# A change to a kernel

A Trainium2 kernel in raw Bass. Each change is traced through the code before it is run; then its result is given, and at the end why.

## The inputs

From the reference program:

~~~python
D_MODEL = 2048
BATCH = 1
SEQ = 256
DEPTH = 1
D_MIX = D_MODEL
D_ATTN = D_MIX // 2
D_SSM = D_MIX - D_ATTN
HEAD_DIM = 64
N_Q_HEADS = D_ATTN // HEAD_DIM
N_KV_HEADS = 2
Q_PER_KV = N_Q_HEADS // N_KV_HEADS
D_KV = N_KV_HEADS * HEAD_DIM
WINDOW = 128
BLOCK = 128
NUM_BUCKETS = 32
MAX_DISTANCE = 128
SSM_GROUP = 16
N_SSM_GROUPS = D_SSM // SSM_GROUP
SSM_STATE = 64
DT_MIN = 0.001
DT_MAX = 0.1
N_EXPERT_GROUPS = 4
EXPERTS_PER_GROUP = 8
TOP_K = 2
D_FF_EXPERT = 512
D_IN_PROJ = D_ATTN + 2 * D_KV + D_SSM
EPS = 1e-6
NEG_INF = -1e30
kernel_name = "hymba_swa_s5_hiermoe_block"
_drawn_inputs = setup_inputs
def setup_inputs(seed: int = 0) -> dict:
    key = jax.random.key(seed)
    ks = jax.random.split(key, 32)
    f32 = jnp.float32
    nrm = lambda k, shape, scale: jax.random.normal(k, shape, f32) * scale
    L = DEPTH
    G, P, HG = N_SSM_GROUPS, SSM_STATE, SSM_GROUP
    NG, E, F = N_EXPERT_GROUPS, EXPERTS_PER_GROUP, D_FF_EXPERT
    lam_im = (jnp.pi * jnp.arange(P, dtype=f32))[None, None, :] + nrm(ks[6], (L, G, P), 0.01)
    log_dt = jax.random.uniform(ks[7], (L, G), f32, math.log(DT_MIN), math.log(DT_MAX))
    return {
        "x": nrm(ks[0], (BATCH, SEQ, D_MODEL), 1.0),
        "rel_bias_table": nrm(ks[1], (NUM_BUCKETS, N_Q_HEADS), 0.5),
        "g_norm_mix": 1.0 + nrm(ks[2], (L, D_MODEL), 0.02),
        "w_in": nrm(ks[3], (L, D_MODEL, D_IN_PROJ), D_MODEL ** -0.5),
        "attn_sinks": nrm(ks[4], (L, N_Q_HEADS), 0.5),
        "lam_re": -0.5 + nrm(ks[5], (L, G, P), 0.01),
        "lam_im": lam_im,
        "log_dt": log_dt,
        "ssm_b_re": nrm(ks[8], (L, G, P, HG), (2.0 * HG) ** -0.5),
        "ssm_b_im": nrm(ks[9], (L, G, P, HG), (2.0 * HG) ** -0.5),
        "ssm_c_re": nrm(ks[10], (L, G, HG, P), (2.0 * P) ** -0.5),
        "ssm_c_im": nrm(ks[11], (L, G, HG, P), (2.0 * P) ** -0.5),
        "ssm_d": nrm(ks[12], (L, G, HG), 1.0),
        "w_glu": nrm(ks[13], (L, D_SSM, D_SSM), D_SSM ** -0.5),
        "b_glu": nrm(ks[14], (L, D_SSM), 0.02),
        "g_attn_out": 1.0 + nrm(ks[15], (L, D_ATTN), 0.02),
        "g_ssm_out": 1.0 + nrm(ks[16], (L, D_SSM), 0.02),
        "w_out": nrm(ks[17], (L, D_MIX, D_MODEL), D_MIX ** -0.5),
        "g_norm_ffn": 1.0 + nrm(ks[18], (L, D_MODEL), 0.02),
        "w_router_group": nrm(ks[19], (L, D_MODEL, NG), D_MODEL ** -0.5),
        "b_router_group": nrm(ks[20], (L, NG), 0.01),
        "w_router_expert": nrm(ks[21], (L, NG, D_MODEL, E), D_MODEL ** -0.5),
        "b_router_expert": nrm(ks[22], (L, NG, E), 0.01),
        "w_gate": nrm(ks[23], (L, NG, E, D_MODEL, F), D_MODEL ** -0.5),
        "w_up": nrm(ks[24], (L, NG, E, D_MODEL, F), D_MODEL ** -0.5),
        "w_down": nrm(ks[25], (L, NG, E, F, D_MODEL), F ** -0.5),
        "g_final": 1.0 + nrm(ks[26], (D_MODEL,), 0.02),
    }
def setup_inputs(seed=0):
    import zlib
    import numpy as np
    out = dict(_drawn_inputs(seed))
    spreads = {}
    factors = {'attn_sinks': 3.529,
     'lam_re': 8.0,
     'b_glu': 6.556,
     'g_attn_out': 4.316,
     'g_ssm_out': 4.005,
     'g_norm_ffn': 3.786,
     'b_router_group': 4.876,
     'b_router_expert': 7.642,
     'g_final': 2.902}
    for name, (base, spread) in spreads.items():
        noise = np.random.default_rng([zlib.crc32(name.encode()), seed]).standard_normal(out[name].shape)
        drawn = base * np.exp(spread * noise) if base else spread * noise
        out[name] = __import__('jax').numpy.asarray(drawn.astype(out[name].dtype))
    for name, factor in factors.items():
        out[name] = (out[name] * factor).astype(out[name].dtype)
    return out
~~~

## The kernel

This version passes the check below. Parts that the changes do not touch are left out, as marked.

~~~python
from contextlib import ExitStack
import concourse.bass as bass
from concourse import mybir
F32 = mybir.dt.float32
I32 = mybir.dt.int32
ALU = mybir.AluOpType
ACT = mybir.ActivationFunctionType
AX = mybir.AxisListType.X
P = 128
D, T, TB = 2048, 256, 2
DC = D // P
NH, HD = 16, 64
W = 128
G, SC, NS = 64, 16, 64
NPAIR = G // 2
Q = 4
NCH = T // Q
HP = NPAIR // 2
NE, NG, EG, FF = 32, 4, 8, 512
SLOTS = 2 * T
CAP = 64
XMAX = SLOTS // CAP
PADDED = SLOTS + CAP
RING, SLOT = 6, 4096
PRE = 2
N_WIN, N_GLU, N_OUT = 9, 2, 8
NPRE = N_WIN + N_GLU + N_OUT
EPS = 1e-6
NEG = -1e30
PI = 3.14159265358979
MAGIC = 12582912.0
TWO_PI_HI = 6.28125
TWO_PI_LO = 2 * PI - TWO_PI_HI
def bcast(ap, axis, n):
    v = ap.unsqueeze(axis)
    shape = list(v.shape)
    shape[axis] = n
    return v.broadcast_to(shape)
class Count:
    def __init__(self, sem):
        self.sem, self.n = sem, 0
    def inc(self, ins, by=1):
        self.n += by
        ins.then_inc(self.sem, by)
        return self.n
def hymba_block(nc, a, out):
    with ExitStack() as ctx:
        def sem(name):
            return ctx.enter_context(nc.semaphore(name))
        arena = ctx.enter_context(nc.sbuf_tensor("arena", [P, RING * SLOT + 2 * 9216 + 2 * 4096], F32))
        psum = ctx.enter_context(nc.psum_tensor("psum", [P, 8, 512], F32))
        skew = nc.dram_tensor("bias_skew", [NH, P, 384], F32, kind="Internal")
        def view(start, shape):
            n = 1
            for s in shape:
                n *= s
            v = arena[:, start:start + n]
            if len(shape) > 1:
                names = ["a", "b", "c", "d"][:len(shape)]
                v = v.rearrange(f"p ({' '.join(names)}) -> p {' '.join(names)}",
                                **dict(zip(names[1:], shape[1:])))
            return v
        def small(name, shape, dt=F32):
            return ctx.enter_context(nc.sbuf_tensor(name, [P] + shape, dt))
        ssm_params = ctx.enter_context(nc.sbuf_tensor("ssm_params", [P, 42 * NPAIR], F32))
# ... lines 66 to 75 left out
        bias = view(C0, [NH, 2 * W])
        scores = [view(C0 + 4096 + 768 * k, [2, 3 * W]) for k in range(3)]
        attnT = view(C0 + 6400, [8, T])
        kk = view(C0 + 8448, [2, T])
        vv = view(C0 + 8960, [TB, 2 * HD])
        bbar_r = view(C0 + 9216, [NPAIR, 2 * SC])
        bbar_i = view(C0 + 10240, [NPAIR, 2 * SC])
        craw_r = view(C0 + 11264, [NPAIR, SC])
        craw_i = view(C0 + 11776, [NPAIR, SC])
# ... lines 85 to 92 left out
        attn_rs = view(C0 + 4096, [T])
        M0 = RING * SLOT
        u4 = view(M0, [NPAIR, NCH])
        BP = (M0 + 2048, BP1)
# ... lines 97 to 102 left out
        cp_r = view(M0 + 10240, [HP, Q, 2 * SC])
        cp_i = view(M0 + 12288, [HP, Q, 2 * SC])
        toep = view(M0 + 14336, [HP, Q, 2 * SC])
# ... lines 106 to 116 left out
        uT = view(R1, [8, T])
        qT = view(R1 + 2048, [8, T])
        R2 = R1 + 4096
        hT = view(R2, [DC, T])
        mixT = view(R2, [DC, T])
# ... lines 122 to 133 left out
        sgate = view(M0 + 4096, [8, T])
        ysq = view(M0 + 6144, [8, T])
        attn_sq = view(M0 + 8192, [8, T])
        ssm = view(R2 + 2048, [8, T])
        ssm_rs = view(M0 + 10240, [T])
        ident, ones = small("ident", [P]), small("ones", [P])
        g_mix, g_ffn = small("g_mix", [DC]), small("g_ffn", [DC])
        g_attn, g_ssm = small("g_attn", [8]), small("g_ssm", [8])
        d_skip, b_glu = small("d_skip", [8]), small("b_glu", [8])
        sinks, b_rt = small("sinks", [NH]), small("b_rt", [NG + NE])
        lam_r, lam_i, dt = param(NPAIR), param(NPAIR), param(NPAIR)
        pw_r, pw_i = param(Q + 1, NPAIR), param(Q + 1, NPAIR)
# ... lines 146 to 153 left out
        consumed = sem("ring_consumed")
# ... lines 155 to 163 left out
        proj_out = sem("proj_out")
# ... lines 165 to 169 left out
        bp_ready, cp_ready = sem("bp_ready"), sem("cp_ready")
        bt_t, bt_out = sem("bt_t"), sem("bt_out")
        toep_zero, toep_mm, toep_out = sem("toep_zero"), sem("toep_mm"), sem("toep_out")
        v_mm, v_read = sem("v_mm"), sem("v_read")
        w_ready, y_mm, y_out = sem("w_ready"), sem("y_mm"), sem("y_out")
        sc_mm, sc_read, sc_ready = sem("sc_mm"), sem("sc_read"), sem("sc_ready")
        probs = sem("probs")
        normed, pt_t, pt_out, pv_mm, pv_out = (sem(n) for n in ("normed", "pt_t", "pt_out", "pv_mm", "pv_out"))
        asq_ready, asq_mm, asq_rt, attn_out = (sem(n) for n in ("asq_ready", "asq_mm", "asq_rt", "attn_out"))
        gelu_in, gelu_out = sem("gelu_in"), sem("gelu_out")
        glu_mm, glu_sig, ssq_ready, ssq_mm, ssq_rt, ssm_out = (sem(n) for n in (
            "glu_mm", "glu_sig", "ssq_ready", "ssq_mm", "ssq_rt", "ssm_out"))
        x1_out, x1_sq, x1_rt, h2_ready = (sem(n) for n in (
            "x1_out", "x1_sq", "x1_rt", "h2_ready"))
# ... lines 184 to 197 left out
        itab = ctx.enter_context(nc.sbuf_tensor("itab", [P, 80], I32))
# ... lines 199 to 228 left out
        block = ctx.enter_context(nc.Block())
        def glu_rows(k):
            return a["w_glu"].rearrange("(c p) n -> p c n", p=P)[:, :, 512 * k:512 * (k + 1)]
        W_IN_COLS = [1280 + 256 * k for k in range(4)] + [1024] + [256 * k for k in range(4)]
        def slot3(k, chunks):
            return ring[k].rearrange("p (c n) -> p c n", c=chunks)
        GATE_A, UP_A, GATE_B, UP_B, DOWN_A, DOWN_B = range(6)
# ... lines 236 to 296 left out
        def _(pool):
            me = Count(pool_self)
            def link(ins):
                pool.wait_ge(pool_self, me.inc(ins))
# ... lines 301 to 323 left out
                    pool.tensor_copy(u4v[32 * s:32 * s + 32, q], uTs[32 * q:32 * q + 32, s]).then_inc(u4_ready, 1)
            pool.wait_ge(u4_ready, 8)
            for half in range(2):
                pool.wait_ge(cp_ready, half + 1)
                pool.memset(toep[:], 0.0).then_inc(toep_zero, 1)
            pool.wait_ge(consumed, NPRE)
            link(pool.memset(tri[:, :], 1.0))
            pool.affine_select(out=tri[:, :], in_=tri[:, :], compare_op=ALU.is_gt, fill=0.0, base=0,
# ... lines 332 to 359 left out
        def _(sc):
            nc_s = nc.scalar
            me = Count(act)
            def link(ins):
                sc.wait_ge(act, me.inc(ins))
# ... lines 365 to 403 left out
            def kv_piece():
                sc.wait_ge(consumed, 5)
                for half in range(2):
                    for g in range(2):
                        link(nc_s.copy(kk[64 * half:64 * half + 64, g, :], psum[64 * g:64 * g + 64, 0, 0:T]))
                nc_s.copy(vv[:, :, :], psum[:, 0, T:2 * T].rearrange("p (a b) -> p a b", a=2)).then_inc(proj_out, 1)
            def transposed_b(half):
                if half == 1:
                    sc.wait_ge(w_ready, 1)
                for k in range(8):
                    sc.wait_ge(bt_t, 8 * half + k + 1)
                    dst = (bt_r if k % 2 == 0 else bt_i)[:, 4 * (k // 2):4 * (k // 2) + 4, :]
                    nc_s.copy(dst, psum[:, 2 + k % 4, :].rearrange("p (a b) -> p a b", a=4)).then_inc(bt_out, 1)
            def toeplitz(half):
                sc.wait_ge(toep_zero, half + 1)
                sc.wait_ge(toep_mm, half + 1)
                tv = toep.rearrange("p (k i) t c -> p i k t c", i=4)
                for i in range(4):
                    src = psum[32 * i:32 * i + 32, 6, :].rearrange("p (k t c) -> p k t c", k=4, t=Q)
                    for s in range(Q):
                        nc_s.copy(tv[32 * s:32 * s + 32, i, :, s:Q, :].rearrange("p k t c -> p k (t c)"),
                                  src[:, :, 0:Q - s, :].rearrange("p k t c -> p k (t c)")).then_inc(toep_out, 1)
            def q_pieces(n0, n1):
                for n in range(n0, n1):
                    sc.wait_ge(consumed, n + 1)
                    c = 2 * (n - 5)
                    nc_s.mul(qT[:, c:c + 2, :], psum[:, n % 2, :].rearrange("p (a b) -> p a b", a=2), HD ** -0.5).then_inc(proj_out, 1)
            def ssm_outputs(half):
                sc.wait_ge(y_mm, half + 1)
                src = psum[:, 6:8, :].rearrange("p b (c q t) -> p q (b c) t", q=4, t=NCH)
                for q in range(4):
                    for t in range(Q):
                        dst = ssm[32 * q:32 * q + 32, 4 * half:4 * half + 4, :].rearrange("p c (t s) -> p s c t", s=Q)[:, t]
                        nc_s.copy(dst, src[32 * t:32 * t + 32, q]).then_inc(y_out, 1)
            def exps(b):
                sc.wait_ge(sc_ready, b + 1)
                s2, m2, a2, e2 = scores[b % 3], mxs[b % 2], sums[b % 2], esink[b % 2]
                for h in range(2):
                    nc_s.activation(s2[:, h, 0:W], s2[:, h, 0:W], ACT.Exp, bias=m2[:, h, 0:1], accum_out=a2[:, h, 0:1]).then_inc(probs, 1)
                    nc_s.activation(s2[:, h, W:3 * W], s2[:, h, W:3 * W], ACT.Exp, bias=m2[:, h, 1:2], accum_out=a2[:, h, 1:2]).then_inc(probs, 1)
                nc_s.activation(e2[:, :, :], e2[:, :, :], ACT.Exp).then_inc(probs, 1)
            def probs_back(b):
                for h in range(2):
                    sc.wait_ge(pt_t, 2 * b + h + 1)
                    nc_s.copy(scores[b % 3][:, h, :], psum[:, 6 + h, 0:3 * W]).then_inc(pt_out, 1)
            def attn_rows(b):
                sc.wait_ge(pv_mm, b + 1)
                nc_s.copy(attnT[:, b, :], psum[:, b % 2, 0:T]).then_inc(pv_out, 1)
            def gelu(half):
                sc.wait_ge(gelu_in, half + 1)
                ys = ssm[:, 4 * half:4 * half + 4, :]
                nc_s.activation(ys, ys, ACT.Gelu_apprx_tanh).then_inc(gelu_out, 1)
            transposed_b(0)
            toeplitz(0)
            kv_piece()
            q_pieces(5, 9)
            transposed_b(1)
            ssm_outputs(0)
            for b in range(10):
                if b < 8:
                    exps(b)
                if 1 <= b < 9:
                    probs_back(b - 1)
                if b >= 2:
                    attn_rows(b - 2)
            gelu(0)
            toeplitz(1)
            sc.wait_ge(asq_mm, 2)
            nc_s.activation(attn_rs[:, :], attn_rs[:, :], ACT.Sqrt).then_inc(asq_rt, 1)
            ssm_outputs(1)
            gelu(1)
            for c in range(8):
                sc.wait_ge(glu_mm, c + 1)
                nc_s.activation(sgate[:, c, :], psum[:, c % 2, 0:T], ACT.Sigmoid, bias=b_glu[:, c:c + 1]).then_inc(glu_sig, 1)
            sc.wait_ge(ssq_mm, 2)
            nc_s.activation(ssm_rs[:, :], ssm_rs[:, :], ACT.Sqrt).then_inc(ssq_rt, 1)
            sc.wait_ge(ssm_out, 8)
            sc.dma_start(wr[:, :, :], a["w_router"]).then_inc(router_in, 16)
            for k in range(N_OUT):
# ... lines 483 to 520 left out
        def _(v):
            me = Count(dve)
            nv = nc.vector
            def link(ins):
                v.wait_ge(dve, me.inc(ins))
            TT, TS, STT = nv.tensor_tensor, nv.tensor_scalar, nv.scalar_tensor_tensor
# ... lines 527 to 599 left out
            def input_matrix(half):
                js = slice(HP * half, HP * half + HP)
                for g in range(2):
                    ps, cols = slice(64 * g, 64 * g + 64), slice(SC * g, SC * g + SC)
                    def steps(m):
                        return bcast(m, 2, Q)
                    def chans(m):
                        return bcast(m[ps, :, js].rearrange("p k j -> p j k"), 3, SC)
                    br, bi = steps(bbar_r[ps, js, cols]), steps(bbar_i[ps, js, cols])
                    tmp = (cp_i[ps, :, :, cols] if half == 0 else spare[ps])
                    o_r, o_i = bp_r[half][ps, :, :, cols], bp_i[half][ps, :, :, cols]
                    link(TT(tmp, bi, chans(rev_i), ALU.mult))
                    link(TT(o_r, br, chans(rev_r), ALU.mult))
                    link(TT(o_r, o_r, tmp, ALU.subtract))
                    link(TT(tmp, br, chans(rev_i), ALU.mult))
                    link(TT(o_i, bi, chans(rev_r), ALU.mult))
                    last = TT(o_i, o_i, tmp, ALU.add)
                    last.then_inc(bp_ready, 1)
            def output_matrix(half):
                js = slice(HP * half, HP * half + HP)
                if half == 1:
                    v.wait_ge(y_mm, 1)
                for g in range(2):
                    ps, cols = slice(64 * g, 64 * g + 64), slice(SC * g, SC * g + SC)
                    cr, ci = bcast(craw_r[ps, js], 2, Q), bcast(craw_i[ps, js], 2, Q)
                    pr = bcast(pw_r[ps, 0:Q, js].rearrange("p k j -> p j k"), 3, SC)
                    pi = bcast(pw_i[ps, 0:Q, js].rearrange("p k j -> p j k"), 3, SC)
                    tmp, o_r, o_i = toep[ps, :, :, cols], cp_r[ps, :, :, cols], cp_i[ps, :, :, cols]
                    link(TT(tmp, ci, pi, ALU.mult))
                    link(TT(o_r, cr, pr, ALU.mult))
                    link(TT(o_r, o_r, tmp, ALU.subtract))
                    link(TT(tmp, ci, pr, ALU.mult))
                    link(TT(o_i, cr, pi, ALU.mult))
                    if g == 0:
                        link(STT(o_i, o_i, -1.0, tmp, ALU.mult, ALU.subtract))
                    else:
                        STT(o_i, o_i, -1.0, tmp, ALU.mult, ALU.subtract).then_inc(cp_ready, 1)
            def turn_tables(half):
                js = slice(HP * half, HP * half + HP)
                if half == 0:
                    v.wait_ge(bp_ready, 4)
                else:
                    v.wait_ge(w_ready, 1)
                link(nv.memset(cos_t[:, :, 0:1], 1.0))
                link(nv.memset(sin_t[:, :, 0:1], 0.0))
                for k in range(6):
                    n = 1 << k
                    er, ei = bcast(e_r[:, k, js], 2, n), bcast(e_i[:, k, js], 2, n)
                    c0, s0 = cos_t[:, :, 0:n], sin_t[:, :, 0:n]
                    c1_, s1_ = cos_t[:, :, n:2 * n], sin_t[:, :, n:2 * n]
                    link(TT(turn_a[:, :, 0:n], s0, ei, ALU.mult))
                    link(TT(turn_b[:, :, 0:n], c0, ei, ALU.mult))
                    link(TT(c1_, c0, er, ALU.mult))
                    link(TT(s1_, s0, er, ALU.mult))
                    link(TT(c1_, c1_, turn_a[:, :, 0:n], ALU.subtract))
                    link(TT(s1_, s1_, turn_b[:, :, 0:n], ALU.add))
            def scan(half):
                js = slice(HP * half, HP * half + HP)
                zr0, zi0, ta0, tb0 = z_r[half], z_i[half], tmp_a[half], tmp_b[half]
                v.wait_ge(v_mm, half + 1)
                link(nv.memset(zr0[:, :, 0:1], 0.0))
                link(nv.memset(zi0[:, :, 0:1], 0.0))
                vr = psum[:, 2:4, :].rearrange("p b (j c) -> p (b j) c", c=NCH)[:, :, 0:NCH - 1]
                vi = psum[:, 4:6, :].rearrange("p b (j c) -> p (b j) c", c=NCH)[:, :, 0:NCH - 1]
                co, si = cos_t[:, :, 1:NCH], sin_t[:, :, 1:NCH]
                zr, zi, ta, tb = (m[:, :, 1:NCH] for m in (zr0, zi0, ta0, tb0))
                link(TT(zr, vr, co, ALU.mult))
                link(TT(ta, vi, si, ALU.mult))
                link(TT(zi, vi, co, ALU.mult))
                TT(tb, vr, si, ALU.mult).then_inc(v_read, 1)
                v.wait_ge(v_read, half + 1)
                link(TT(zr, zr, ta, ALU.add))
                link(TT(zi, zi, tb, ALU.subtract))
                link(nv.memset(decay[:, :, 0:1], 0.0))
                link(nv.tensor_copy(decay[:, :, 1:NCH], bcast(mag[:, js], 2, NCH - 1)))
                flat = lambda m: m.rearrange("p j c -> p (j c)")
                link(nv.tensor_tensor_scan(flat(ta0), flat(decay), flat(zr0), 0.0, ALU.mult, ALU.add))
                link(nv.tensor_tensor_scan(flat(tb0), flat(decay), flat(zi0), 0.0, ALU.mult, ALU.add))
                link(TT(zr0, ta0, cos_t, ALU.mult))
                link(TT(decay, tb0, sin_t, ALU.mult))
                link(TT(zr0, zr0, decay, ALU.subtract))
                link(TT(zi0, ta0, sin_t, ALU.mult))
                link(TT(decay, tb0, cos_t, ALU.mult))
                TT(zi0, zi0, decay, ALU.add).then_inc(w_ready, 1)
            def maxima(b):
                v.wait_ge(sc_mm, b + 1)
                if b == 0:
                    v.wait_ge(bias_in, 64)
                if b >= 3:
                    v.wait_ge(pv_mm, b - 2)
                hs2 = slice(2 * b, 2 * b + 2)
                bank, s2, m2 = psum[:, 2 + 2 * (b % 2):4 + 2 * (b % 2), :], scores[b % 3], mxs[b % 2]
                link(TT(s2[:, :, 0:W], bank[:, :, 0:W], bias[:, hs2, W:2 * W], ALU.add))
                TT(s2[:, :, W:3 * W], bank[:, :, W:3 * W], bias[:, hs2, :], ALU.add).then_inc(sc_read, 1)
                v.wait_ge(sc_read, b + 1)
                link(nv.tensor_reduce(m2[:, :, 0], s2[:, :, 0:W], AX, ALU.max))
                link(nv.tensor_reduce(m2[:, :, 1], s2[:, :, W:3 * W], AX, ALU.max))
                sk = bcast(sinks[:, hs2], 2, 2)
                link(TT(m2[:, :, :], m2[:, :, :], sk, ALU.max))
                link(TT(esink[b % 2][:, :, :], sk, m2[:, :, :], ALU.subtract))
                TS(m2[:, :, :], m2[:, :, :], -1.0, None, ALU.mult).then_inc(sc_ready, 1)
            def normalise(b):
                s2, a2, r2 = scores[b % 3], sums[b % 2], recs[b % 2]
                v.wait_ge(probs, 5 * (b + 1))
                link(TT(a2[:, :, :], a2[:, :, :], esink[b % 2][:, :, :], ALU.add))
                link(nv.reciprocal(r2[:, :, :], a2[:, :, :]))
                for h in range(2):
                    TS(s2[:, h, 0:W], s2[:, h, 0:W], r2[:, h, 0:1], None, ALU.mult).then_inc(normed, 1)
                    TS(s2[:, h, W:3 * W], s2[:, h, W:3 * W], r2[:, h, 1:2], None, ALU.mult).then_inc(normed, 1)
            def skip(half):
                v.wait_ge(y_out, 16 * (half + 1))
                for c in range(4 * half, 4 * half + 4):
                    ins = STT(ssm[:, c, :], uT[:, c, :], d_skip[:, c:c + 1], ssm[:, c, :], ALU.mult, ALU.add)
                    if c % 4 < 3:
                        link(ins)
                    else:
                        ins.then_inc(gelu_in, 1)
            spare = view(M0 + 16384, [HP, Q, SC])
            input_matrix(0)
            output_matrix(0)
            input_matrix(1)
            turn_tables(0)
            scan(0)
            turn_tables(1)
            scan(1)
            for b in range(9):
                if b < 8:
                    maxima(b)
                if b >= 1:
                    normalise(b - 1)
                if b == 4:
                    output_matrix(1)
                if b == 5:
                    skip(0)
            v.wait_ge(pv_out, 8)
            for c in range(8):
                TT(attn_sq[:, c, :], attnT[:, c, :], attnT[:, c, :], ALU.mult).then_inc(asq_ready, 1)
            v.wait_ge(asq_mm, 1)
            TS(attn_rs[:, :], psum[:, 2, 0:T], 1.0 / (NH * HD), EPS, ALU.mult, ALU.add).then_inc(asq_mm, 1)
            v.wait_ge(asq_rt, 1)
            link(nv.reciprocal(attn_rs[:, :], attn_rs[:, :]))
            for c in range(8):
                STT(mixT[:, c, :], attnT[:, c, :], g_attn[:, c:c + 1], attn_rs[:, :], ALU.mult, ALU.mult).then_inc(attn_out, 1)
            skip(1)
            v.wait_ge(glu_mm, 8)
            for c in range(8):
                v.wait_ge(glu_sig, c + 1)
                link(TT(ssm[:, c, :], ssm[:, c, :], sgate[:, c, :], ALU.mult))
                TT(ysq[:, c, :], ssm[:, c, :], ssm[:, c, :], ALU.mult).then_inc(ssq_ready, 1)
            v.wait_ge(ssq_mm, 1)
            TS(ssm_rs[:, :], psum[:, 6, 0:T], 1.0 / (G * SC), EPS, ALU.mult, ALU.add).then_inc(ssq_mm, 1)
            v.wait_ge(ssq_rt, 1)
            link(nv.reciprocal(ssm_rs[:, :], ssm_rs[:, :]))
            for c in range(8):
                STT(mixT[:, 8 + c, :], ssm[:, c, :], g_ssm[:, c:c + 1], ssm_rs[:, :], ALU.mult, ALU.mult).then_inc(ssm_out, 1)
            v.wait_ge(x_again, 32)
            for k in range(N_OUT):
                v.wait_ge(consumed, N_WIN + N_GLU + k + 1)
                xs = x1[:, :, 256 * k:256 * (k + 1)]
                TT(xs, psum[:, k % 2, :].rearrange("p (b n) -> p b n", b=TB), xs, ALU.add).then_inc(x1_out, 1)
            v.wait_ge(x1_sq, TB * N_OUT)
            link(nv.tensor_reduce(stat[:, 16:18], tok_sq[:, :, :], AX, ALU.add))
            TS(stat[:, 18:20], stat[:, 16:18], 1.0 / D, EPS, ALU.mult, ALU.add).then_inc(x1_rt, 1)
# ... lines 763 to 889 left out
        def _(pe):
# ... lines 891 to 904 left out
            def take():
                n = piece[0]
                piece[0] += 1
                k = n % PRE
                pe.wait_ge(landed[k], 16 * (n // PRE + 1))
                return ring[k]
            def project(n):
                w = take().rearrange("p (c n) -> p c n", c=DC)
                if n >= 2:
                    pe.wait_ge(proj_out, n - 1)
                for m in range(2):
                    if n == 4 and m == 1:
                        break
                    for k in range(DC):
                        last = mm(psum[:, n % 2, T * m:T * m + T], w[:, k, P * m:P * m + P], hT[:, k, :],
                                  start=(k == 0), stop=(k == DC - 1))
                if n == 4:
                    for b in range(TB):
                        for k in range(DC):
                            last = mm(psum[:, 0, T + P * b:T + P * b + P], hT[:, k, P * b:P * b + P], w[:, k, P:2 * P],
                                      start=(k == 0), stop=(k == DC - 1))
                last.then_inc(consumed, 1)
# ... lines 927 to 929 left out
            def ssm_transposes(half):
                pe.wait_ge(bp_ready, 2 * half + 2)
                for k in range(8):
                    if k >= 4:
                        pe.wait_ge(bt_out, 8 * half + k - 3)
                    elif half == 1:
                        pe.wait_ge(v_read, 1)
                    src = (bp_r if k % 2 == 0 else bp_i)[half]
                    for i in range(4):
                        last = tr(psum[:, 2 + k % 4, P * i:P * i + P],
                                  src[:, 4 * (k // 2) + i, :, :].rearrange("p s c -> p (s c)"), ident[:, :])
                    last.then_inc(bt_t, 1)
            def ssm_toeplitz(half):
                pe.wait_ge(cp_ready, half + 1)
                if half == 1:
                    pe.wait_ge(pt_out, 16)
                for k in range(4):
                    for part, (bb, cc) in enumerate(((bbar_r, cp_r), (bbar_i, cp_i))):
                        for i in range(4):
                            j = 4 * k + i
                            last = mm(psum[32 * i:32 * i + 32, 6, P * k:P * k + P], bb[:, HP * half + j, :],
                                      cc[:, j].rearrange("p s c -> p (s c)"), start=(part == 0), stop=(part == 1))
                last.then_inc(toep_mm, 1)
            def ssm_inject(half):
                pe.wait_ge(u4_ready, 8)
                pe.wait_ge(u4_act, 8)
                pe.wait_ge(bt_out, 8 * half + 8)
                for part, bt in enumerate((bt_r, bt_i)):
                    for j in range(HP):
                        last = mm(psum[:, 2 + 2 * part + j // 8, NCH * (j % 8):NCH * (j % 8) + NCH], bt[:, j, :],
                                  u4[:, HP * half + j, :], start=True, stop=True)
                last.then_inc(v_mm, 1)
            def ssm_output(half):
                pe.wait_ge(w_ready, half + 1)
                pe.wait_ge(toep_out, 16 * (half + 1))
                for j in range(HP):
                    o = psum[:, 6 + j // 8, NCH * (j % 8):NCH * (j % 8) + NCH]
                    mm(o, cp_r[:, j].rearrange("p s c -> p (s c)"), z_r[half][:, j, :], start=True, stop=False)
                    mm(o, cp_i[:, j].rearrange("p s c -> p (s c)"), z_i[half][:, j, :], start=False, stop=False)
                    last = mm(o, toep[:, j].rearrange("p s c -> p (s c)"), u4[:, HP * half + j, :], start=False, stop=True)
                last.then_inc(y_mm, 1)
            def attn_scores(b):
                if b < 2:
                    pe.wait_ge(v_read, 2)
                else:
                    pe.wait_ge(sc_read, b - 1)
                for q0, n0, k0, n in ((0, 0, 0, W), (W, W, 0, 2 * W)):
                    for h in range(2):
                        ps = slice(64 * h, 64 * h + 64)
                        last = mm(psum[:, 2 + 2 * (b % 2) + h, n0:n0 + n], qT[ps, b, q0:q0 + W], kk[ps, b // 4, k0:k0 + n],
                                  start=True, stop=True)
                last.then_inc(sc_mm, 1)
            def attn_transposes(b):
                if b == 0:
                    pe.wait_ge(y_out, 16)
                for h in range(2):
                    pe.wait_ge(normed, 4 * b + 2 * h + 2)
                    for i in range(3):
                        last = tr(psum[:, 6 + h, W * i:W * i + W], scores[b % 3][:, h, W * i:W * i + W], ident[:, :])
                    last.then_inc(pt_t, 1)
            def attn_values(b):
                pe.wait_ge(pt_out, 2 * b + 2)
                if b >= 2:
                    pe.wait_ge(pv_out, b - 1)
                kv = slice(HD * (b // 4), HD * (b // 4) + HD)
                for h in range(2):
                    mm(psum[64 * h:64 * h + 64, b % 2, 0:T], vv[:, 0, kv], scores[b % 3][:, h, 0:T], start=True, stop=False)
                for h in range(2):
                    last = mm(psum[64 * h:64 * h + 64, b % 2, W:T], vv[:, 1, kv], scores[b % 3][:, h, T:T + W],
                              start=False, stop=True)
                last.then_inc(pv_mm, 1)
            ssm_transposes(0)
            ssm_toeplitz(0)
            project(4)
            ssm_inject(0)
            for n in range(5, 9):
                project(n)
            ssm_transposes(1)
            ssm_inject(1)
            ssm_output(0)
            pe.wait_ge(proj_out, 9)
            attn_scores(0)
            attn_scores(1)
            for b in range(8):
                attn_transposes(b)
                if b + 2 < 8:
                    attn_scores(b + 2)
                attn_values(b)
            ssm_toeplitz(1)
            for c in range(8):
                pe.wait_ge(asq_ready, c + 1)
                last = mm(psum[:, 2, 0:T], ones[:, :], attn_sq[:, c, :], start=(c == 0), stop=(c == 7))
            last.then_inc(asq_mm, 1)
            ssm_output(1)
            pe.wait_ge(gelu_out, 2)
            pe.wait_ge(pv_out, 8)
            for n in range(N_GLU):
                w = take().rearrange("p (c n) -> p c n", c=8)
                for m in range(4):
                    c = 4 * n + m
                    if c >= 2:
                        pe.wait_ge(glu_sig, c - 1)
                    for k in range(8):
                        last = mm(psum[:, c % 2, 0:T], w[:, k, P * m:P * m + P], ssm[:, k, :], start=(k == 0), stop=(k == 7))
                    last.then_inc(glu_mm, 1)
                pe.wait_ge(glu_mm, 4 * n + 4)
                pe.nop().then_inc(consumed, 1)
            pe.wait_ge(y_out, 32)
            for c in range(8):
                pe.wait_ge(ssq_ready, c + 1)
                last = mm(psum[:, 6, 0:T], ones[:, :], ysq[:, c, :], start=(c == 0), stop=(c == 7))
            last.then_inc(ssq_mm, 1)
            pe.wait_ge(attn_out, 8)
            pe.wait_ge(ssm_out, 8)
            pe.wait_ge(glu_sig, 8)
            for n in range(N_OUT):
                w = take().rearrange("p (c n) -> p c n", c=DC)
                if n >= 2:
                    pe.wait_ge(x1_out, n - 1)
                for b in range(TB):
                    for k in range(DC):
                        last = mm(psum[:, n % 2, 256 * b:256 * b + 256], mixT[:, k, P * b:P * b + P], w[:, k, :],
                                  start=(k == 0), stop=(k == DC - 1))
                last.then_inc(consumed, 1)
            pe.wait_ge(h2_ready, 2)
            hv2 = h2.rearrange("p b (q c) -> p b c q", c=DC)
# ... lines 1056 to 1153 left out
    buckets, half = 32, 16
# ... lines 1155 to 1164 left out
def kernel(**inputs):
# ... lines 1166 to 1191 left out
    for name, v in arrays.items():
        v = np.ascontiguousarray(v)
        feed[f"in_{name}"] = v
        aps[name] = nc.dram_tensor(f"in_{name}", v.shape, mybir.dt.from_np(v.dtype), kind="ExternalInput").ap()
    out = nc.dram_tensor("out_block", (T, D), F32, kind="ExternalOutput").ap()
# ... lines 1197 to 1200 left out
~~~

## The check

Each version is built for the chip and then run in the instruction-level simulator with its race detector on. The run must end, and the outputs must be finite and agree with the reference within bounds. A version can fail by a data race, a semaphore race, a deadlock, NaN or inf, wrong values, a read of memory that it has not written, or a refusal by the build. The simulator fills memory that was never written with NaN and refuses most reads of bytes that still belong to an earlier tile.

## Change 1, to the kernel above

~~~diff
--- before.py
+++ after.py
@@ -136,6 +136,7 @@
         attn_sq = view(M0 + 8192, [8, T])
         ssm = view(R2 + 2048, [8, T])
         ssm_rs = view(M0 + 10240, [T])
+        y_first = view(M0 + 7168, [4, T])
         ident, ones = small("ident", [P]), small("ones", [P])
         g_mix, g_ffn = small("g_mix", [DC]), small("g_ffn", [DC])
         g_attn, g_ssm = small("g_attn", [8]), small("g_ssm", [8])
@@ -229,6 +230,8 @@
         block = ctx.enter_context(nc.Block())
         def glu_rows(k):
             return a["w_glu"].rearrange("(c p) n -> p c n", p=P)[:, :, 512 * k:512 * (k + 1)]
+        proj_bank = lambda n: n % 2 if n < 6 else 0
+        GLU_BANKS = (0, 1, 4, 5)
         W_IN_COLS = [1280 + 256 * k for k in range(4)] + [1024] + [256 * k for k in range(4)]
         def slot3(k, chunks):
             return ring[k].rearrange("p (c n) -> p c n", c=chunks)
@@ -324,7 +327,7 @@
                     pool.tensor_copy(u4v[32 * s:32 * s + 32, q], uTs[32 * q:32 * q + 32, s]).then_inc(u4_ready, 1)
             pool.wait_ge(u4_ready, 8)
             for half in range(2):
-                pool.wait_ge(cp_ready, half + 1)
+                pool.wait_ge(cp_ready, 2 * half + 2)
                 pool.memset(toep[:], 0.0).then_inc(toep_zero, 1)
             pool.wait_ge(consumed, NPRE)
             link(pool.memset(tri[:, :], 1.0))
@@ -419,7 +422,7 @@
                 sc.wait_ge(toep_mm, half + 1)
                 tv = toep.rearrange("p (k i) t c -> p i k t c", i=4)
                 for i in range(4):
-                    src = psum[32 * i:32 * i + 32, 6, :].rearrange("p (k t c) -> p k t c", k=4, t=Q)
+                    src = psum[32 * i:32 * i + 32, 6 if half == 0 else 0, :].rearrange("p (k t c) -> p k t c", k=4, t=Q)
                     for s in range(Q):
                         nc_s.copy(tv[32 * s:32 * s + 32, i, :, s:Q, :].rearrange("p k t c -> p k (t c)"),
                                   src[:, :, 0:Q - s, :].rearrange("p k t c -> p k (t c)")).then_inc(toep_out, 1)
@@ -427,13 +430,15 @@
                 for n in range(n0, n1):
                     sc.wait_ge(consumed, n + 1)
                     c = 2 * (n - 5)
-                    nc_s.mul(qT[:, c:c + 2, :], psum[:, n % 2, :].rearrange("p (a b) -> p a b", a=2), HD ** -0.5).then_inc(proj_out, 1)
+                    nc_s.mul(qT[:, c:c + 2, :], psum[:, proj_bank(n), :].rearrange("p (a b) -> p a b", a=2), HD ** -0.5).then_inc(proj_out, 1)
             def ssm_outputs(half):
                 sc.wait_ge(y_mm, half + 1)
-                src = psum[:, 6:8, :].rearrange("p b (c q t) -> p q (b c) t", q=4, t=NCH)
+                bank = 6 if half == 0 else 2
+                src = psum[:, bank:bank + 2, :].rearrange("p b (c q t) -> p q (b c) t", q=4, t=NCH)
+                y = y_first if half == 0 else ssm[:, 4:8, :]
                 for q in range(4):
                     for t in range(Q):
-                        dst = ssm[32 * q:32 * q + 32, 4 * half:4 * half + 4, :].rearrange("p c (t s) -> p s c t", s=Q)[:, t]
+                        dst = y[32 * q:32 * q + 32, :, :].rearrange("p c (t s) -> p s c t", s=Q)[:, t]
                         nc_s.copy(dst, src[32 * t:32 * t + 32, q]).then_inc(y_out, 1)
             def exps(b):
                 sc.wait_ge(sc_ready, b + 1)
@@ -448,33 +453,37 @@
                     nc_s.copy(scores[b % 3][:, h, :], psum[:, 6 + h, 0:3 * W]).then_inc(pt_out, 1)
             def attn_rows(b):
                 sc.wait_ge(pv_mm, b + 1)
-                nc_s.copy(attnT[:, b, :], psum[:, b % 2, 0:T]).then_inc(pv_out, 1)
+                nc_s.copy(attnT[:, b, :], psum[:, 1, 0:T]).then_inc(pv_out, 1)
             def gelu(half):
                 sc.wait_ge(gelu_in, half + 1)
                 ys = ssm[:, 4 * half:4 * half + 4, :]
                 nc_s.activation(ys, ys, ACT.Gelu_apprx_tanh).then_inc(gelu_out, 1)
+            kv_piece()
             transposed_b(0)
             toeplitz(0)
-            kv_piece()
-            q_pieces(5, 9)
+            q_pieces(5, 7)
             transposed_b(1)
             ssm_outputs(0)
             for b in range(10):
                 if b < 8:
                     exps(b)
+                if b in (2, 4):
+                    q_pieces(6 + b // 2, 7 + b // 2)
+                if b == 6:
+                    toeplitz(1)
+                if b == 8:
+                    gelu(0)
                 if 1 <= b < 9:
                     probs_back(b - 1)
                 if b >= 2:
                     attn_rows(b - 2)
-            gelu(0)
-            toeplitz(1)
+            ssm_outputs(1)
+            gelu(1)
             sc.wait_ge(asq_mm, 2)
             nc_s.activation(attn_rs[:, :], attn_rs[:, :], ACT.Sqrt).then_inc(asq_rt, 1)
-            ssm_outputs(1)
-            gelu(1)
             for c in range(8):
                 sc.wait_ge(glu_mm, c + 1)
-                nc_s.activation(sgate[:, c, :], psum[:, c % 2, 0:T], ACT.Sigmoid, bias=b_glu[:, c:c + 1]).then_inc(glu_sig, 1)
+                nc_s.activation(sgate[:, c, :], psum[:, GLU_BANKS[c % 4], 0:T], ACT.Sigmoid, bias=b_glu[:, c:c + 1]).then_inc(glu_sig, 1)
             sc.wait_ge(ssq_mm, 2)
             nc_s.activation(ssm_rs[:, :], ssm_rs[:, :], ACT.Sqrt).then_inc(ssq_rt, 1)
             sc.wait_ge(ssm_out, 8)
@@ -615,25 +624,21 @@
                     link(TT(o_i, bi, chans(rev_r), ALU.mult))
                     last = TT(o_i, o_i, tmp, ALU.add)
                     last.then_inc(bp_ready, 1)
-            def output_matrix(half):
+            def output_matrix(half, g):
                 js = slice(HP * half, HP * half + HP)
                 if half == 1:
                     v.wait_ge(y_mm, 1)
-                for g in range(2):
-                    ps, cols = slice(64 * g, 64 * g + 64), slice(SC * g, SC * g + SC)
-                    cr, ci = bcast(craw_r[ps, js], 2, Q), bcast(craw_i[ps, js], 2, Q)
-                    pr = bcast(pw_r[ps, 0:Q, js].rearrange("p k j -> p j k"), 3, SC)
-                    pi = bcast(pw_i[ps, 0:Q, js].rearrange("p k j -> p j k"), 3, SC)
-                    tmp, o_r, o_i = toep[ps, :, :, cols], cp_r[ps, :, :, cols], cp_i[ps, :, :, cols]
-                    link(TT(tmp, ci, pi, ALU.mult))
-                    link(TT(o_r, cr, pr, ALU.mult))
-                    link(TT(o_r, o_r, tmp, ALU.subtract))
-                    link(TT(tmp, ci, pr, ALU.mult))
-                    link(TT(o_i, cr, pi, ALU.mult))
-                    if g == 0:
-                        link(STT(o_i, o_i, -1.0, tmp, ALU.mult, ALU.subtract))
-                    else:
-                        STT(o_i, o_i, -1.0, tmp, ALU.mult, ALU.subtract).then_inc(cp_ready, 1)
+                ps, cols = slice(64 * g, 64 * g + 64), slice(SC * g, SC * g + SC)
+                cr, ci = bcast(craw_r[ps, js], 2, Q), bcast(craw_i[ps, js], 2, Q)
+                pr = bcast(pw_r[ps, 0:Q, js].rearrange("p k j -> p j k"), 3, SC)
+                pi = bcast(pw_i[ps, 0:Q, js].rearrange("p k j -> p j k"), 3, SC)
+                tmp, o_r, o_i = toep[ps, :, :, cols], cp_r[ps, :, :, cols], cp_i[ps, :, :, cols]
+                link(TT(tmp, ci, pi, ALU.mult))
+                link(TT(o_r, cr, pr, ALU.mult))
+                link(TT(o_r, o_r, tmp, ALU.subtract))
+                link(TT(tmp, ci, pr, ALU.mult))
+                link(TT(o_i, cr, pi, ALU.mult))
+                STT(o_i, o_i, -1.0, tmp, ALU.mult, ALU.subtract).then_inc(cp_ready, 1)
             def turn_tables(half):
                 js = slice(HP * half, HP * half + HP)
                 if half == 0:
@@ -708,15 +713,22 @@
                     TS(s2[:, h, W:3 * W], s2[:, h, W:3 * W], r2[:, h, 1:2], None, ALU.mult).then_inc(normed, 1)
             def skip(half):
                 v.wait_ge(y_out, 16 * (half + 1))
+                if half == 0:
+                    v.wait_ge(consumed, N_WIN)
                 for c in range(4 * half, 4 * half + 4):
-                    ins = STT(ssm[:, c, :], uT[:, c, :], d_skip[:, c:c + 1], ssm[:, c, :], ALU.mult, ALU.add)
+                    y = y_first[:, c, :] if half == 0 else ssm[:, c, :]
+                    ins = STT(ssm[:, c, :], uT[:, c, :], d_skip[:, c:c + 1], y, ALU.mult, ALU.add)
                     if c % 4 < 3:
                         link(ins)
                     else:
                         ins.then_inc(gelu_in, 1)
             spare = view(M0 + 16384, [HP, Q, SC])
+            def square(c):
+                v.wait_ge(pv_out, c + 1)
+                TT(attn_sq[:, c, :], attnT[:, c, :], attnT[:, c, :], ALU.mult).then_inc(asq_ready, 1)
             input_matrix(0)
-            output_matrix(0)
+            output_matrix(0, 0)
+            output_matrix(0, 1)
             input_matrix(1)
             turn_tables(0)
             scan(0)
@@ -727,36 +739,37 @@
                     maxima(b)
                 if b >= 1:
                     normalise(b - 1)
-                if b == 4:
-                    output_matrix(1)
-                if b == 5:
+                if b in (1, 3):
+                    output_matrix(1, b // 2)
+                if b == 6:
                     skip(0)
-            v.wait_ge(pv_out, 8)
-            for c in range(8):
-                TT(attn_sq[:, c, :], attnT[:, c, :], attnT[:, c, :], ALU.mult).then_inc(asq_ready, 1)
+                if b >= 3:
+                    square(b - 3)
+            square(6)
+            square(7)
+            skip(1)
             v.wait_ge(asq_mm, 1)
-            TS(attn_rs[:, :], psum[:, 2, 0:T], 1.0 / (NH * HD), EPS, ALU.mult, ALU.add).then_inc(asq_mm, 1)
+            TS(attn_rs[:, :], psum[:, 6, 0:T], 1.0 / (NH * HD), EPS, ALU.mult, ALU.add).then_inc(asq_mm, 1)
             v.wait_ge(asq_rt, 1)
             link(nv.reciprocal(attn_rs[:, :], attn_rs[:, :]))
             for c in range(8):
                 STT(mixT[:, c, :], attnT[:, c, :], g_attn[:, c:c + 1], attn_rs[:, :], ALU.mult, ALU.mult).then_inc(attn_out, 1)
-            skip(1)
-            v.wait_ge(glu_mm, 8)
             for c in range(8):
                 v.wait_ge(glu_sig, c + 1)
-                link(TT(ssm[:, c, :], ssm[:, c, :], sgate[:, c, :], ALU.mult))
-                TT(ysq[:, c, :], ssm[:, c, :], ssm[:, c, :], ALU.mult).then_inc(ssq_ready, 1)
+                link(TT(sgate[:, c, :], ssm[:, c, :], sgate[:, c, :], ALU.mult))
+                TT(ysq[:, c, :], sgate[:, c, :], sgate[:, c, :], ALU.mult).then_inc(ssq_ready, 1)
             v.wait_ge(ssq_mm, 1)
-            TS(ssm_rs[:, :], psum[:, 6, 0:T], 1.0 / (G * SC), EPS, ALU.mult, ALU.add).then_inc(ssq_mm, 1)
+            TS(ssm_rs[:, :], psum[:, 7, 0:T], 1.0 / (G * SC), EPS, ALU.mult, ALU.add).then_inc(ssq_mm, 1)
+            v.wait_ge(glu_mm, 8)
             v.wait_ge(ssq_rt, 1)
             link(nv.reciprocal(ssm_rs[:, :], ssm_rs[:, :]))
             for c in range(8):
-                STT(mixT[:, 8 + c, :], ssm[:, c, :], g_ssm[:, c:c + 1], ssm_rs[:, :], ALU.mult, ALU.mult).then_inc(ssm_out, 1)
+                STT(mixT[:, 8 + c, :], sgate[:, c, :], g_ssm[:, c:c + 1], ssm_rs[:, :], ALU.mult, ALU.mult).then_inc(ssm_out, 1)
             v.wait_ge(x_again, 32)
             for k in range(N_OUT):
                 v.wait_ge(consumed, N_WIN + N_GLU + k + 1)
                 xs = x1[:, :, 256 * k:256 * (k + 1)]
-                TT(xs, psum[:, k % 2, :].rearrange("p (b n) -> p b n", b=TB), xs, ALU.add).then_inc(x1_out, 1)
+                TT(xs, psum[:, 2 * (k % 2):2 * (k % 2) + TB, 0:256], xs, ALU.add).then_inc(x1_out, 1)
             v.wait_ge(x1_sq, TB * N_OUT)
             link(nv.tensor_reduce(stat[:, 16:18], tok_sq[:, :, :], AX, ALU.add))
             TS(stat[:, 18:20], stat[:, 16:18], 1.0 / D, EPS, ALU.mult, ALU.add).then_inc(x1_rt, 1)
@@ -911,12 +924,12 @@
             def project(n):
                 w = take().rearrange("p (c n) -> p c n", c=DC)
                 if n >= 2:
-                    pe.wait_ge(proj_out, n - 1)
+                    pe.wait_ge(proj_out, n if n > 6 else n - 1)
                 for m in range(2):
                     if n == 4 and m == 1:
                         break
                     for k in range(DC):
-                        last = mm(psum[:, n % 2, T * m:T * m + T], w[:, k, P * m:P * m + P], hT[:, k, :],
+                        last = mm(psum[:, proj_bank(n), T * m:T * m + T], w[:, k, P * m:P * m + P], hT[:, k, :],
                                   start=(k == 0), stop=(k == DC - 1))
                 if n == 4:
                     for b in range(TB):
@@ -940,14 +953,14 @@
                                   src[:, 4 * (k // 2) + i, :, :].rearrange("p s c -> p (s c)"), ident[:, :])
                     last.then_inc(bt_t, 1)
             def ssm_toeplitz(half):
-                pe.wait_ge(cp_ready, half + 1)
+                pe.wait_ge(cp_ready, 2 * half + 2)
                 if half == 1:
-                    pe.wait_ge(pt_out, 16)
+                    pe.wait_ge(proj_out, 9)
                 for k in range(4):
                     for part, (bb, cc) in enumerate(((bbar_r, cp_r), (bbar_i, cp_i))):
                         for i in range(4):
                             j = 4 * k + i
-                            last = mm(psum[32 * i:32 * i + 32, 6, P * k:P * k + P], bb[:, HP * half + j, :],
+                            last = mm(psum[32 * i:32 * i + 32, 6 if half == 0 else 0, P * k:P * k + P], bb[:, HP * half + j, :],
                                       cc[:, j].rearrange("p s c -> p (s c)"), start=(part == 0), stop=(part == 1))
                 last.then_inc(toep_mm, 1)
             def ssm_inject(half):
@@ -962,13 +975,16 @@
             def ssm_output(half):
                 pe.wait_ge(w_ready, half + 1)
                 pe.wait_ge(toep_out, 16 * (half + 1))
+                if half == 1:
+                    pe.wait_ge(sc_read, 7)
                 for j in range(HP):
-                    o = psum[:, 6 + j // 8, NCH * (j % 8):NCH * (j % 8) + NCH]
+                    o = psum[:, (6 if half == 0 else 2) + j // 8, NCH * (j % 8):NCH * (j % 8) + NCH]
                     mm(o, cp_r[:, j].rearrange("p s c -> p (s c)"), z_r[half][:, j, :], start=True, stop=False)
                     mm(o, cp_i[:, j].rearrange("p s c -> p (s c)"), z_i[half][:, j, :], start=False, stop=False)
                     last = mm(o, toep[:, j].rearrange("p s c -> p (s c)"), u4[:, HP * half + j, :], start=False, stop=True)
                 last.then_inc(y_mm, 1)
             def attn_scores(b):
+                pe.wait_ge(proj_out, 6 + b // 2)
                 if b < 2:
                     pe.wait_ge(v_read, 2)
                 else:
@@ -989,67 +1005,86 @@
                     last.then_inc(pt_t, 1)
             def attn_values(b):
                 pe.wait_ge(pt_out, 2 * b + 2)
-                if b >= 2:
-                    pe.wait_ge(pv_out, b - 1)
+                if b >= 1:
+                    pe.wait_ge(pv_out, b)
                 kv = slice(HD * (b // 4), HD * (b // 4) + HD)
                 for h in range(2):
-                    mm(psum[64 * h:64 * h + 64, b % 2, 0:T], vv[:, 0, kv], scores[b % 3][:, h, 0:T], start=True, stop=False)
+                    mm(psum[64 * h:64 * h + 64, 1, 0:T], vv[:, 0, kv], scores[b % 3][:, h, 0:T], start=True, stop=False)
                 for h in range(2):
-                    last = mm(psum[64 * h:64 * h + 64, b % 2, W:T], vv[:, 1, kv], scores[b % 3][:, h, T:T + W],
+                    last = mm(psum[64 * h:64 * h + 64, 1, W:T], vv[:, 1, kv], scores[b % 3][:, h, T:T + W],
                               start=False, stop=True)
                 last.then_inc(pv_mm, 1)
+            project(4)
             ssm_transposes(0)
             ssm_toeplitz(0)
-            project(4)
             ssm_inject(0)
-            for n in range(5, 9):
-                project(n)
+            project(5)
+            project(6)
             ssm_transposes(1)
             ssm_inject(1)
             ssm_output(0)
-            pe.wait_ge(proj_out, 9)
             attn_scores(0)
             attn_scores(1)
             for b in range(8):
-                attn_transposes(b)
                 if b + 2 < 8:
                     attn_scores(b + 2)
+                attn_transposes(b)
+                if b == 7:
+                    ssm_output(1)
                 attn_values(b)
-            ssm_toeplitz(1)
+                if b in (0, 2):
+                    project(7 + b // 2)
+                if b == 5:
+                    ssm_toeplitz(1)
             for c in range(8):
                 pe.wait_ge(asq_ready, c + 1)
-                last = mm(psum[:, 2, 0:T], ones[:, :], attn_sq[:, c, :], start=(c == 0), stop=(c == 7))
+                last = mm(psum[:, 6, 0:T], ones[:, :], attn_sq[:, c, :], start=(c == 0), stop=(c == 7))
             last.then_inc(asq_mm, 1)
-            ssm_output(1)
-            pe.wait_ge(gelu_out, 2)
+            def glu(w, c, k0, k1):
+                for k in range(k0, k1):
+                    last = mm(psum[:, GLU_BANKS[c % 4], 0:T], w[:, k, P * (c % 4):P * (c % 4) + P], ssm[:, k, :],
+                              start=(k == 0), stop=(k == 7))
+                return last
+            w = take().rearrange("p (c n) -> p c n", c=8)
+            pe.wait_ge(toep_out, 32)
             pe.wait_ge(pv_out, 8)
-            for n in range(N_GLU):
-                w = take().rearrange("p (c n) -> p c n", c=8)
-                for m in range(4):
-                    c = 4 * n + m
-                    if c >= 2:
-                        pe.wait_ge(glu_sig, c - 1)
-                    for k in range(8):
-                        last = mm(psum[:, c % 2, 0:T], w[:, k, P * m:P * m + P], ssm[:, k, :], start=(k == 0), stop=(k == 7))
-                    last.then_inc(glu_mm, 1)
-                pe.wait_ge(glu_mm, 4 * n + 4)
-                pe.nop().then_inc(consumed, 1)
-            pe.wait_ge(y_out, 32)
+            pe.wait_ge(sc_read, 8)
+            for k0, half in ((0, 0), (4, 1)):
+                pe.wait_ge(gelu_out, half + 1)
+                for c in range(4):
+                    last = glu(w, c, k0, k0 + 4)
+                    if half == 1:
+                        last.then_inc(glu_mm, 1)
+            pe.wait_ge(glu_mm, 4)
+            pe.nop().then_inc(consumed, 1)
+            w = take().rearrange("p (c n) -> p c n", c=8)
+            for c in range(4, 8):
+                pe.wait_ge(glu_sig, c - 3)
+                glu(w, c, 0, 8).then_inc(glu_mm, 1)
+            pe.wait_ge(glu_mm, 8)
+            pe.nop().then_inc(consumed, 1)
             for c in range(8):
                 pe.wait_ge(ssq_ready, c + 1)
-                last = mm(psum[:, 6, 0:T], ones[:, :], ysq[:, c, :], start=(c == 0), stop=(c == 7))
+                last = mm(psum[:, 7, 0:T], ones[:, :], ysq[:, c, :], start=(c == 0), stop=(c == 7))
             last.then_inc(ssq_mm, 1)
             pe.wait_ge(attn_out, 8)
-            pe.wait_ge(ssm_out, 8)
+            pe.wait_ge(y_out, 32)
             pe.wait_ge(glu_sig, 8)
+            def w_out(n, w, b, k0, k1):
+                for k in range(k0, k1):
+                    last = mm(psum[:, 2 * (n % 2) + b, 0:256], mixT[:, k, P * b:P * b + P], w[:, k, :],
+                              start=(k == 0), stop=(k == DC - 1))
+                return last
             for n in range(N_OUT):
                 w = take().rearrange("p (c n) -> p c n", c=DC)
                 if n >= 2:
                     pe.wait_ge(x1_out, n - 1)
+                if n == 0:
+                    for b in range(TB):
+                        w_out(n, w, b, 0, 8)
+                    pe.wait_ge(ssm_out, 8)
                 for b in range(TB):
-                    for k in range(DC):
-                        last = mm(psum[:, n % 2, 256 * b:256 * b + 256], mixT[:, k, P * b:P * b + P], w[:, k, :],
-                                  start=(k == 0), stop=(k == DC - 1))
+                    last = w_out(n, w, b, 8 if n == 0 else 0, DC)
                 last.then_inc(consumed, 1)
             pe.wait_ge(h2_ready, 2)
             hv2 = h2.rearrange("p b (q c) -> p b c q", c=DC)
~~~

### Trace

**Step 1. The hunks in order.**
- New view `y_first`, M0+7168..8192, which is the upper half of `ysq`.
- `proj_bank`: pieces 4 to 8 use banks 0, 1, 0, 0, 0. `GLU_BANKS` = 0, 1, 4, 5.
- Pool: the `toep` memset waits on `cp_ready` 2 and 4.
- ScalarE: toeplitz half 1 reads bank 0; q pieces read `proj_bank`; `ssm_outputs` half 0 goes to `y_first`, half 1 comes from banks 2 and 3; `attn_rows` reads bank 1. `kv_piece` comes first; q pieces 7 and 8, `toeplitz(1)` and `gelu(0)` move into the attention loop.
- VectorE: `output_matrix` is split by `g`, each call incrementing `cp_ready`; `skip(0)` reads `y_first`; `square(c)` is interleaved; the GLU product goes to `sgate`; the sums are read from banks 6 and 7; the w_out sums are read from bank pairs.
- TensorE: matching waits and banks, a new order, split GLU and w_out matmuls.

**Step 2. Projection banks and `proj_out`.** `project(6)` writes bank 0 after `proj_out` 5, which `kv_piece` raises after reading bank 0. `project(7)` waits for 7, raised by the read of piece 6, and `project(8)` waits for 8. `attn_scores(b)` waits for `6 + b // 2`: 6 at b=0, 7 at b=2, 9 at b=6. The last is piece 8, whose rows are `qT` 6 and 7. The counts match.

**Step 3. `cp_ready`.** Each `output_matrix(half, g)` increments once, so half 0 ends at 2 and half 1 at 4. Pool and TensorE both wait for `2 * half + 2`. Half 1 begins after `y_mm` 1, so `ssm_output(0)` has read `cp_r`, `cp_i` and `toep`. No early memset of `toep` can slip in.

**Step 4. `y_first` and `hT`.** `ssm` shares the upper half of `hT`, and projections 7 and 8 still read `hT` during attention. `skip(0)` writes `ssm` only after `consumed` reaches N_WIN = 9, incremented by the last matmul of `project(8)`. Half 1 of `ssm` is written after `y_mm` 2, later than `project(8)` on TensorE. `y_first` has a writer before `skip(0)`: `y_out` 16. What else occupies M0+7168 earlier (the views between `BP` and `cp_r`) is left out, so nothing is claimed there.

**Step 5. Early `kv_piece`.** It writes `kk` and `vv` before the transposed-B work. Any earlier tenant of C0+8448..9216 among the omitted views is unseen.

**Step 6. Can the in-loop q pieces block?** ScalarE at b=2 runs `exps(2)`, then waits for `consumed` 8, which `project(7)` gives after `attn_values(0)`. That needs `pt_out` 2, raised by `probs_back(0)` at ScalarE b=1. At b=4, `consumed` 9 follows `attn_values(2)`, which needs `pt_out` 6, raised by `probs_back(2)` at b=3. `exps(4)` needs scores 4, issued at TensorE b=2 ahead of that projection. Both places proceed: work behind `attn_values(n)` is awaited at ScalarE b=n+2.

**Step 7. Does `toeplitz(1)` keep that distance?** ScalarE at b=6 runs, in program order:
- `exps(6)`;
- `toeplitz(1)`, with `sc.wait_ge(toep_mm, half + 1)`, so 2;
- `probs_back(5)`;
- `attn_rows(4)`.

TensorE at b=5 runs `attn_scores(7)`, `attn_transposes(5)`, then `attn_values(5)`, and only afterwards `if b == 5: ssm_toeplitz(1)`. `attn_values(5)` opens with `pe.wait_ge(pt_out, 2 * b + 2)`, which is 12.

`pt_out` is incremented only in `probs_back`, twice per call. Before ScalarE reaches `toeplitz(1)` it has run `probs_back(0)` to `probs_back(4)`, giving 10. Values 11 and 12 come from `probs_back(5)`, behind `toeplitz(1)` in the same stream.

`toep_mm` is incremented once per `ssm_toeplitz` call. It is 1 after half 0, and the second increment sits behind the wait for `pt_out` 12. The cycle is: ScalarE waits for `toep_mm` 2; TensorE waits for `pt_out` 12; each increment lies past the other's wait.

**Step 8. Can anything break the cycle?** An engine's instructions follow its own stream, and the Trainium skill's PSUM page calls the ScalarE queue strict FIFO. TensorE's reordering only pulls LDWEIGHTS ahead, with matmuls in program order by its TensorE page, so the toeplitz matmuls do not pass `attn_values(5)`. The old code called `toeplitz(1)` after all of `probs_back`, which removed any such cycle.

**Step 9. Do the streams get that far?** `exps(6)` needs `sc_ready` 7 from `maxima(6)`, which needs `sc_mm` 7 from scores 6 (TensorE b=4) and `pv_mm` 4 from values 3. Scores 6 waits for `proj_out` 9, raised at ScalarE b=4. VectorE at b=6 also runs `normalise(5)`, `skip(0)` and `square(3)`. `square(3)` needs `pv_out` 4, raised by `attn_rows(3)` at ScalarE b=5. None of these waits needs an event beyond the stalled pair, so both engines arrive and stop.

**Step 10. Remaining places.**
- `ssm_output(1)` writes banks 2 and 3 after `sc_read` 7, which covers scores 6.
- Toeplitz half 1 in bank 0 waits for `proj_out` 9.
- `attn_values(b)` waits for `pv_out` b on its single bank 1.
- The GLU matmuls on banks 0, 1, 4, 5 wait for `toep_out` 32, `pv_out` 8 and `sc_read` 8. The second round waits for `glu_sig` c-3.
- `mixT[8 + c]` overwrites `ssm` only after `glu_mm` 8.
- w_out bank pairs 0/1 and 2/3 come after `glu_sig` 8 and `y_out` 32.

No order is missing among these.

**Step 11. Weighing.** The cycle of step 7 holds on every schedule, whatever the timing. The unseen tenants of `y_first` and `kk` are only possibilities. The forecast is a hang in the attention phase, with ScalarE at `toep_mm` 2 and TensorE at `pt_out` 12.

Verdict before the run: it deadlocks (chance of passing: 2 in 100).

### Result

The version deadlocked.

~~~text
DeadlockException: Deadlock detected!
simulate(): machine quiescent with 35 timeline(s) still parked — deadlock:
  core 0 I-1613: parked on SemWait { wait: SyncWait { sync_type: semaphore, id: 155, ant_name: Some("pv_out"), wait_mode: sem_ge_imm, wait_value: Some(5), wait_reg: None }, receive_overhead_ns: 7 }
  core 0 I-273: parked on SemWait { wait: SyncWait { sync_type: semaphore, id: 106, ant_name: Some("ring_consumed"), wait_mode: sem_ge_imm, wait_value: Some(19), wait_reg: None }, receive_overhead_ns: 35 }
[cut]
~~~

## Trying a fix

Step 7 names this cycle. The cut message shows its dependents: `pv_out` 5 fits VectorE's `square(4)`, and `ring_consumed` 19 Pool's NPRE wait. ScalarE's `toeplitz(1)` must follow `probs_back(5)` and also `attn_rows(4)`; changing its index to 7 supplies both.

~~~diff
--- before.py
+++ after.py
@@ -470,5 +470,5 @@
                 if b in (2, 4):
                     q_pieces(6 + b // 2, 7 + b // 2)
-                if b == 6:
+                if b == 7:
                     toeplitz(1)
                 if b == 8:
~~~

At ScalarE b=7, `pt_out` 12 and `pv_out` 5 have been raised, so `attn_values(5)` and `ssm_toeplitz(1)` can finish. `toep_out` 32 still comes before `probs_back(7)`, and `ssm_output(1)` needs nothing later from ScalarE. No count or bank changes. The remaining risk is a race hidden by the hang, likeliest where the earlier `square` writes or `y_first` meet views in left-out lines; it is moderate. Chance of passing: 82 in 100.

The patched version passed the check.

The run confirms that the check passes once `toeplitz(1)` stands in trip 7; the patched version was not run on a chip. The patch cures the cycle: it adds no wait and leaves the change's other hunks whole. It gives up one trip of earliness, as `toeplitz(1)` now follows `exps(7)` but still runs inside the attention loop. The check reported no race at `square` or `y_first`, whose neighbouring views are left out.

## Why change 1 failed

The deciding rule comes from the code: each of the two increments stands in its own engine's stream behind that engine's wait for the other. The Trainium skill's PSUM page makes ScalarE's queue strict FIFO and keeps matmuls in program order, so a chip would hang too (not run). Before the change, `toeplitz(1)` stood after the whole loop, behind every `probs_back` and `attn_rows`.

The trace in hindsight. The forecast was right. Step 7 decided it, and step 9 showed that both engines reach those waits. The trace did not follow VectorE to the printed `pv_out` wait, which is a consequence of the same stall.

Steps 4 and 5 left open the earlier tenants of `y_first`, `kk` and `vv`, because those views are omitted. The patched version keeps both placements and passed, so the check finds no fault there, and none in the orders of step 10; that settles nothing about a chip.

To carry over. When a wait is moved into a software-pipelined loop, place it after every increment that its producer still needs, directly or through another engine, from the waiting engine. Here work behind `attn_values(n)` can be awaited at ScalarE trip n+2, or at the end of trip n+1, once `probs_back(n)` and `attn_rows(n-1)` have been issued, but not before them.
